# A change to a kernel

A Trainium2 kernel in raw Bass. Each change is traced through the code before it is run; then its result is given, and at the end why.

## The inputs

From the reference program:

~~~python
D_MODEL = 1024
BATCH = 1
SEQ = 512
DEPTH = 1
CHUNK = 64
N_MEM = 256
EPS = 1e-6
A_HEADS = 16
A_KV_HEADS = 2
A_HEAD_DIM = 64
A_GROUP = A_HEADS // A_KV_HEADS
WINDOW = 128
WIN_CHUNKS = WINDOW // CHUNK
KEY_SPAN = WIN_CHUNKS * CHUNK
REL_BUCKETS = 32
REL_MAX_DIST = WINDOW
X_HEADS = 4
X_HEAD_DIM = 128
POOL_WINDOWS = (2, 4, 8, 16)
POOL_GROUPS = len(POOL_WINDOWS)
POOL_GROUP_DIM = 128
POOL_WIDTH = POOL_GROUPS * POOL_GROUP_DIM
N_BRANCH = 3
D_FF = -(-8 * D_MODEL // 768) * 256
A_Q = A_HEADS * A_HEAD_DIM
A_KV = A_KV_HEADS * A_HEAD_DIM
X_Q = X_HEADS * X_HEAD_DIM
IN_COLS = A_Q + 2 * A_KV + X_Q + POOL_WIDTH + N_BRANCH * D_MODEL
kernel_name = "hybrid_swa_sink_pool_memxattn_block"
_drawn_inputs = setup_inputs
def setup_inputs(seed: int = 0) -> dict:
    key = jax.random.key(seed)
    ks = jax.random.split(key, 24)
    f32 = jnp.float32
    def nrm(k, shape, fan_in):
        return jax.random.normal(k, shape, f32) * (fan_in ** -0.5)
    def gain(k, shape):
        return jnp.ones(shape, f32) + 0.02 * jax.random.normal(k, shape, f32)
    L = DEPTH
    return {
        "x": jax.random.normal(ks[0], (BATCH, SEQ, D_MODEL), f32),
        "mem": jax.random.normal(ks[1], (BATCH, N_MEM, D_MODEL), f32),
        "norm_mix_pre": gain(ks[2], (L, D_MODEL)),
        "norm_mix_post": gain(ks[3], (L, D_MODEL)),
        "norm_mem": gain(ks[4], (L, D_MODEL)),
        "w_in": nrm(ks[5], (L, D_MODEL, IN_COLS), D_MODEL),
        "rel_bias": 0.1 * jax.random.normal(ks[6], (REL_BUCKETS, A_HEADS), f32),
        "attn_sinks": 0.5 * jax.random.normal(ks[7], (L, A_HEADS), f32),
        "w_mem_kv": nrm(ks[8], (L, D_MODEL, 2 * X_Q), D_MODEL),
        "w_pool_map": nrm(ks[9], (L, POOL_GROUPS, POOL_GROUP_DIM, POOL_GROUP_DIM), POOL_GROUP_DIM),
        "pool_scale": gain(ks[10], (L, POOL_WIDTH)),
        "w_branch_a": nrm(ks[11], (L, A_Q, D_MODEL), A_Q),
        "w_branch_x": nrm(ks[12], (L, X_Q, D_MODEL), X_Q),
        "w_branch_p": nrm(ks[13], (L, POOL_WIDTH, D_MODEL), POOL_WIDTH),
        "w_out": nrm(ks[14], (L, D_MODEL, D_MODEL), D_MODEL),
        "norm_ffn_pre": gain(ks[15], (L, D_MODEL)),
        "norm_ffn_post": gain(ks[16], (L, D_MODEL)),
        "w_ffn_gate": nrm(ks[17], (L, D_MODEL, D_FF), D_MODEL),
        "w_ffn_up": nrm(ks[18], (L, D_MODEL, D_FF), D_MODEL),
        "w_ffn_down": nrm(ks[19], (L, D_FF, D_MODEL), D_FF),
    }
def setup_inputs(seed=0):
    import zlib
    import numpy as np
    out = dict(_drawn_inputs(seed))
    spreads = {}
    factors = {'norm_mix_pre': 3.073,
     'norm_mix_post': 3.653,
     'norm_mem': 8.0,
     'rel_bias': 14.997,
     'attn_sinks': 64.0,
     'pool_scale': 9.841,
     'norm_ffn_pre': 3.447,
     'norm_ffn_post': 51.976}
    for name, (base, spread) in spreads.items():
        noise = np.random.default_rng([zlib.crc32(name.encode()), seed]).standard_normal(out[name].shape)
        drawn = base * np.exp(spread * noise) if base else spread * noise
        out[name] = __import__('jax').numpy.asarray(drawn.astype(out[name].dtype))
    for name, factor in factors.items():
        out[name] = (out[name] * factor).astype(out[name].dtype)
    return out
~~~

## The kernel

This version passes the check below. Parts that the changes do not touch are left out, as marked.

~~~python
import math
from contextlib import ExitStack
import numpy as np
import concourse.bass as bass
from concourse import mybir
F32 = mybir.dt.float32
F32R = mybir.dt.float32r
BF16 = mybir.dt.bfloat16
ALU = mybir.AluOpType
ACT = mybir.ActivationFunctionType
AX_X = mybir.AxisListType.X
P = 128
SEQ, D, N_MEM = 512, 1024, 256
TT, MT, KT = SEQ // P, N_MEM // P, D // P
# ... lines 15 to 18 left out
X_HEADS = 4
# ... lines 20 to 29 left out
QX_COL = V_COL + P
PIN_COL = QX_COL + X_HEADS * P
GATE_COL = PIN_COL + 4 * P
A_UNITS = GROUPS * NC_
X_UNITS = X_HEADS * 2
UNITS = A_UNITS + X_UNITS
KB = 1024
# ... lines 37 to 44 stand in the diff
def bucket_ranges():
    rel = np.arange(-(KEYS - 1), CHUNK)[::-1]
    nb, n = REL_BUCKETS // 2, np.abs(rel)
    exact = nb // 2
    large = exact + (np.log(np.maximum(n, 1) / exact) / np.log(KEYS / exact) * (nb - exact)).astype(np.int32)
    ids = (rel > 0) * nb + np.where(n < exact, n, np.minimum(large, nb - 1))
    cuts = [0] + [i for i in range(1, len(ids)) if ids[i] != ids[i - 1]] + [len(ids)]
    return [(a, b, int(ids[a])) for a, b in zip(cuts, cuts[1:])]
def products():
    return [("P1", "A11", "B11", "A"), ("P2", "A12", "B21", "B"), ("P6", "S2", "T2", "A"), ("P5", "S1", "T1", "C"),
            ("P7", "S3", "T3", "A"), ("P4", "A22", "T4", "D"), ("P3", "S4", "B22", "C")]
def plan():
# ... lines 57 to 68 left out
    first = steps.index([("pin", 0)])
# ... lines 70 to 73 left out
    for c, at in ((1, n - 2), (0, n - 6)):
# ... lines 75 to 79 left out
def encoder_block(nc, x, mem, g_mix_pre, g_mix_post, g_mem, w_in, rel_bias, sinks, w_mem_kv, w_pool_map,
# ... lines 81 to 87 left out
    at_stream = {g: n for n, g in enumerate(stream)}
# ... lines 89 to 99 left out
    def sb(name, kb, shape, dt=F32):
        return nc.alloc_sbuf_tensor_at(name, shape, dt, offset=BASE + int(kb * KB))
    raw = [sb(f"raw{i}", 8 * i, [P, 2, 1024]) for i in range(2)]
# ... lines 103 to 133 left out
    part = sb("part", 200, [P, SEQ])
# ... lines 135 to 139 left out
    h2 = {}
    for i, b in enumerate(("B11", "B21", "B12", "B22")):
        h2[b] = [sb(f"{b}_{part}", 148 + 8 * i + 4 * m, [P, 4, 2 * P], F32R) for m, part in enumerate(("hi", "lo"))]
    for i, b in enumerate(("T1", "T2", "T3", "T4")):
        h2[b] = [sb(f"{b}_{part}", 40 + 8 * i + 4 * m, [P, 4, 2 * P], F32R) for m, part in enumerate(("hi", "lo"))]
    y = [sb(f"y{i}", 180 + 4 * i, [P, D]) for i in range(2)]
    g_ffn_pre_b = sb("g_ffn_pre_b", 188, [P, D])
# ... lines 147 to 160 stand in the diff
    wd_hi = [sb(f"wd_hi{k}", a, [P, D], F32R) for k, a in enumerate(down_at)]
    wd_lo = [sb(f"wd_lo{k}", a + 4, [P, D], F32R) for k, a in enumerate(down_at)]
    down_f_at = [164, 168] + op_at
    NF = len(down_f_at)
    df_hi = [sb(f"df_hi{k}", a, [P, SEQ], F32R) for k, a in enumerate(down_f_at)]
    df_lo = [sb(f"df_lo{k}", a + 2, [P, SEQ], F32R) for k, a in enumerate(down_f_at)]
# ... lines 167 to 186 left out
    denom = [small(f"denom{i}", [P, 4]) for i in range(2)]
    inv_denom = [small(f"inv_denom{i}", [P, 4]) for i in range(2)]
    assert small_at[0] <= 207.8
    rel_dram = nc.dram_tensor("rel_scratch", [A_HEADS, 192], F32, kind="Internal").ap()
    NORM_MEM, NORM_X, NORM_MIX, NORM_POST = 0, MT, MT + TT, MT + 3 * TT
# ... lines 192 to 198 stand in the diff
            return bk(2 * PAIR_OF[t] + h)
        scores = pair[2]
        def sem(name):
            return ctx.enter_context(nc.semaphore(name))
        raw_in = [sem(f"raw_in{i}") for i in range(2)]
        mem_loaded = [sem(f"mem_loaded{i}") for i in range(MT)]
        x_loaded = [sem(f"x_loaded{i}") for i in range(TT)]
        x_again = [sem(f"x_again{i}") for i in range(TT)]
        gain_loaded = {n: sem(f"gain_{n}") for n in ("mem", "pre", "post", "ffn_pre", "ffn_post")}
        rel_loaded, rel_built, rel_saved, bias_loaded = (sem(n) for n in ("rel_loaded", "rel_built", "rel_saved", "bias_loaded"))
        smalls_loaded = sem("smalls_loaded")
        consts_ready, pads_ready, warmed = sem("consts_ready"), sem("pads_ready"), sem("warmed")
        ones_ready, gain_spread, gain_copied = sem("ones_ready"), sem("gain_spread"), sem("gain_copied")
        pool_chain, vec_chain = sem("pool_chain"), sem("vec_chain")
        weights_hi, weights_split, half_split = sem("weights_hi"), sem("weights_split"), sem("half_split")
        squares_summed, rstd_ready = sem("squares_summed"), sem("rstd_ready")
        rows_normed, rows_turned, turned_hi, turned_split = (sem(n) for n in ("rows_normed", "rows_turned", "turned_hi", "turned_split"))
        tile_full, tile_copied, tile_merged = sem("tile_full"), sem("tile_copied"), sem("tile_merged")
        scores_full, scores_read, neg_max_ready, exps_done = (sem(n) for n in ("scores_full", "scores_read", "neg_max_ready", "exps_done"))
        probs_ready, probs_turned, probsT_ready = (sem(n) for n in ("probs_ready", "probs_turned", "probsT_ready"))
        o_full, o_hi_done, o_split = sem("o_full"), sem("o_hi_done"), sem("o_split")
        pool_diff_ready, map_hi_done = sem("pool_diff_ready"), sem("map_hi_done")
        sigmoid_ready, mixed_ready, mrg_hi_done, mrg_split = (sem(n) for n in ("sigmoid_ready", "mixed_ready", "mrg_hi_done", "mrg_split"))
# ... lines 222 to 228 stand in the diff
        w_in_v = w_in.rearrange("(k p) n -> p k n", p=P)
        w_mem_v = w_mem_kv.rearrange("(k p) n -> p k n", p=P)
        gate_v, up_v = (w.rearrange("(k p) n -> p k n", p=P) for w in (w_gate, w_up))
        wa_v = w_branch_a.rearrange("(k p) n -> p k n", p=P)
        wp_v, wx_v = (w.rearrange("(k p) n -> p k n", p=P) for w in (w_branch_p, w_branch_x))
        def chunk_halves(first):
            kind, n = first
# ... lines 236 to 267 left out
        def wait_split_free(eng, s):
            kind, n = stream[s]
            if kind == "step" and n >= 3:
                eng.wait_ge(tile_full, step_end[n - 3])
            elif kind == "out" and n < 4:
                eng.wait_ge(tile_full, tile_no[("gate", 23)] + 1)
            elif kind == "out":
                eng.wait_ge(tile_full, len(tiles))
                eng.wait_ge(mrg_split, KT)
            elif kind == "ffn" and n < 3:
                eng.wait_ge(tile_full, len(tiles))
# ... lines 279 to 287 stand in the diff
            if s % 2 == 0:
                eng.wait_ge(raw_in[s // 2 % 2], 32 * (s // 4 + 1))
            wait_split_free(eng, s)
            eng.activation(split_at(s)[0], raw_view(s), ACT.Copy).then_inc(weights_hi, 1)
        def split_lo(eng, s):
            eng.wait_ge(weights_hi, s + 1)
            hi, lo = split_at(s)
            eng.tensor_tensor(lo, raw_view(s), hi.bitcast(F32), ALU.subtract).then_inc(weights_split, 1)
# ... lines 296 to 309 left out
        def turned_at(e, hi):
            t, h = (e // 2, e % 2) if e < 2 * MT else (e // 2 - MT, e % 2)
            dst = ((memT_hi, memT_lo) if e < 2 * MT else (hT_hi, hT_lo))[0 if hi else 1]
            return dst[:, 4 * h:4 * h + 4, P * t:P * t + P]
        def as4(v):
            return v.rearrange("p (j q) -> p j q", j=4)
        E_MEM, E_X = 2 * MT, 2 * MT + 2 * TT
        E_MV, E_V = E_X + 2, E_X + 4
        FFN0 = at_stream[("ffn", 0)]
        UP, GATE = FFN0 // 2 % 2, 1 - FFN0 // 2 % 2
        def whole_chunk(i):
# ... lines 321 to 335 stand in the diff
        @block.sync
        def _(sp):
            chunks = len(stream) // 2
            def load_chunk(c):
                if c >= 2:
                    sp.wait_ge(weights_split, 2 * c - 2)
                for h, src in enumerate(chunk_halves(stream[2 * c])):
                    dst = raw[c % 2][:, h, :]
                    if len(src.shape) == 3:
                        dst = dst.rearrange("p (k n) -> p k n", k=4)
                    sp.dma_start(dst, src).then_inc(raw_in[c % 2], 16)
            for m in range(MT):
                sp.dma_start(mem_in[:, m, :], mem[P * m:P * m + P, :]).then_inc(mem_loaded[m], 16)
            sp.dma_start(g_mem_b[:, :], row_bcast(g_mem)).then_inc(gain_loaded["mem"], 16)
            load_chunk(0)
            load_chunk(1)
            for t in range(TT):
                sp.dma_start(x_in[:, t, :], x[P * t:P * t + P, :]).then_inc(x_loaded[t], 16)
# ... lines 354 to 356 left out
            sp.dma_start(scale_p[:, :], pool_scale).then_inc(smalls_loaded, 16)
            for c in range(2, 6):
                load_chunk(c)
            sp.dma_start(w_map[:, :, :], w_pool_map.rearrange("g c d -> c g d")).then_inc(smalls_loaded, 16)
            sp.wait_ge(rel_built, 1)
            sp.dma_start(rel_dram, rel_row[:, :]).then_inc(rel_saved, 16)
            for i in range(4 * GROUPS):
                if i % 3 == 0:
                    load_chunk(6 + i // 3)
                if i == 0:
                    sp.wait_ge(rel_saved, 16)
# ... lines 368 to 372 left out
            last_out = at_stream[("out", KT - 1)] // 2
            for c in range(9, last_out + 1):
                load_chunk(c)
            sp.wait_ge(tile_full, len(tiles))
            for t in range(TT):
                sp.dma_start(x1[:, t, :], x[P * t:P * t + P, :]).then_inc(x_again[t], 16)
            sp.dma_start(g_post_b[:, :], row_bcast(g_mix_post)).then_inc(gain_loaded["post"], 16)
# ... lines 380 to 408 stand in the diff
            for t in range(TT):
                for h in range(2):
                    sp.wait_ge(result_ready, 2 * t + h + 1)
                    sp.dma_start(out[P * t:P * t + P, 512 * h:512 * h + 512], x1[:, t, 512 * h:512 * h + 512])\
                      .then_inc(stored, 16)
            sp.wait_ge(stored, 32 * TT)
        @block.gpsimd
        def _(pool):
# ... lines 417 to 443 left out
            pool.wait_ge(rows_turned, E_V)
# ... lines 445 to 447 left out
            for g, w in enumerate(POOL_WINDOWS):
# ... lines 449 to 453 left out
                while d < w:
                    nxt = pooled[2 + n % 2]
                    link(pool.tensor_tensor(nxt[:, PAD:], cur[:, PAD:], cur[:, PAD - d:PAD + SEQ - d], ALU.add))
                    cur, d, n = nxt, 2 * d, n + 1
                diff = pooled[2 + n % 2]
                link(pool.tensor_scalar(diff[:, PAD:], cur[:, PAD:], 1.0 / w, 0.0, ALU.mult, ALU.add))
                link(pool.tensor_tensor(diff[:, PAD:PAD + w - 1], cur[:, PAD:PAD + w - 1], inv_count[:, 0:w - 1], ALU.mult))
                pool.tensor_tensor(diff[:, PAD:], diff[:, PAD:], src[:, PAD:], ALU.subtract).then_inc(pool_diff_ready, 1)
# ... lines 462 to 489 stand in the diff
            return pooled[2 + (g + 1) % 2]
        @block.scalar
        def _(act):
            act.dma_start(gain_row[:, :], ap(g_mix_pre, 0, [[D, 1], [1, D]])).then_inc(gain_loaded["pre"], 16)
# ... lines 494 to 501 left out
            def turn_hi(e):
                act.wait_ge(rows_turned, e + 1)
                act.activation(turned_at(e, True), as4(bk(4 + e % 4)), ACT.Copy).then_inc(turned_hi, 1)
            def probsT_copy(u):
# ... lines 506 to 508 left out
                act.activation(probsT[:, :, :], as4(bk(6)), ACT.Copy).then_inc(probsT_ready, 1)
# ... lines 510 to 526 left out
            def o_hi(u):
                act.wait_ge(o_full, u + 1)
                act.activation(o_at(u, True), o_psum(u), ACT.Copy).then_inc(o_hi_done, 1)
            def take(t):
# ... lines 531 to 534 left out
                if kind == "mem":
                    dst = mk[:, i, :] if i < X_HEADS else mvT[:, i - X_HEADS, :]
# ... lines 537 to 613 left out
            def h2_hi(t):
                for h in range(2):
                    act.wait_ge(rows_turned, E_V + 2 * t + h + 1)
# ... lines 617 to 622 left out
            for t in range(TT):
                if t >= 1:
                    h2_hi(t - 1)
                act.wait_ge(out_full, t + 1)
                for h in range(2):
                    mean_square(row_bank(t, h), NORM_MIX + 2 * t, square1[:, 0:512], h)
                act.wait_ge(x1_ready, t + 1)
                mean_square(x1[:, t, :], NORM_MIX + 2 * t + 1, square1[:, :])
                if t < 3:
# ... lines 632 to 708 stand in the diff
            for t in range(TT):
                for h in range(2):
                    act.wait_ge(down_full, 2 * t + h + 1)
                    mean_square(row_bank(t, h), NORM_POST + t, square1[:, 0:512], h)
        @block.vector
        def _(dve):
# ... lines 715 to 719 left out
            def norm_rows(dst, src, n, gain):
                dve.wait_ge(rstd_ready, n + 1)
                dve.scalar_tensor_tensor(out=dst, in0=src, scalar=rstd[:, n:n + 1], in1=gain, op0=ALU.mult,
                                         op1=ALU.mult).then_inc(rows_normed, 1)
            def turn_lo(e):
                dve.wait_ge(turned_hi, e + 1)
                dve.tensor_tensor(turned_at(e, False), as4(bk(4 + e % 4)), turned_at(e, True).bitcast(F32),
                                  ALU.subtract).then_inc(turned_split, 1)
# ... lines 728 to 781 left out
            def merge(t):
# ... lines 783 to 790 left out
                dst = mixed[j % 2] if kind == "a" else part
# ... lines 792 to 810 left out
            hi, lo = split_at(0)
# ... lines 812 to 821 left out
            for s in range(NS):
# ... lines 823 to 852 left out
                if s == 11:
                    for e in range(E_X, E_V):
                        dve.wait_ge(rows_turned, e + 1)
                        if e < E_MV:
                            dst = mv[:, e - E_X, :, :]
                        else:
                            dst = v_c[:, 4 * (e - E_MV):4 * (e - E_MV) + 4, :]
                        dve.tensor_copy(dst, as4(bk(4 + e % 4))).then_inc(turned_split, 1)
# ... lines 861 to 866 left out
            def gained(t, h, n, number, y=y):
                dve.wait_ge(squares_summed, norm_part[n] + h + 1)
                dve.tensor_tensor(y[t % 2][:, 512 * h:512 * h + 512], row_bank(t, h),
                                  g_post_b[:, 512 * h:512 * h + 512], ALU.mult).then_inc(rows_gained, 1)
                dve.wait_ge(rows_gained, number)
# ... lines 872 to 874 left out
            def h2_lo(t):
                for h in range(2):
                    dve.wait_ge(turned_hi, E_X + 2 * t + h + 1)
                    dve.tensor_tensor(h2_at(t, h, False), as4(row_bank(t, h)), h2_at(t, h, True).bitcast(F32),
                                      ALU.subtract).then_inc(turned_split, 1)
# ... lines 880 to 884 left out
            for t in range(TT):
# ... lines 886 to 888 left out
                if t >= 2:
                    dve.wait_ge(rows_turned, E_V + 2 * t - 2)
                for h in range(2):
                    gained(t, h, NORM_MIX + 2 * t, 2 * t + h + 1)
                dve.wait_ge(rstd_ready, NORM_MIX + 2 * t + 1)
                add_rows(t, NORM_MIX + 2 * t, 0, D).then_inc(x1_ready, 1)
                if t < 3:
                    split_lo(dve, done)
# ... lines 897 to 911 stand in the diff
                hi, lo = h2[b]
                dve.wait_ge(t_hi_done, number)
# ... lines 914 to 985 stand in the diff
            dve.wait_ge(gain_loaded["ffn_post"], 16)
            for t in range(TT):
                if t >= 2:
                    dve.wait_ge(result_ready, 2 * t - 2)
                for h in range(2):
                    gained(t, h, NORM_POST + t, 2 * TT + 2 * t + h + 1, y_post)
# ... lines 992 to 995 left out
        def _(pe):
            def three(dst, whi, wlo, xhi, xlo, first, last, swap=False, onto=False):
                pairs = [(whi, xhi), (whi, xlo), (wlo, xhi)]
                if swap:
                    pairs = [(xhi, whi), (xhi, wlo), (xlo, whi)]
                for n, (a, b) in enumerate(pairs):
                    ins = pe.matmul(dst, a, b, start=first and n == 0, stop=last and n == 2,
                                    skip_group_check=onto)
                return ins
            def turn_to(dst, src):
                for i in range(4):
                    ins = pe.transpose(dst[:, P * i:P * i + P], src[:, P * i:P * i + P], ident[:, :])
                ins.then_inc(rows_turned, 1)
            def turn_rows(src, e):
                pe.wait_ge(rows_normed, e // 2 + 1)
                if E_MEM <= e:
                    pe.wait_ge(turned_split, e - 3)
                turn_to(bk(4 + e % 4), src)
            def tile(t, s, midway=None):
                kind, i = t
                n = tile_no[t]
                dst = bk(n % 4)
# ... lines 1018 to 1027 left out
                whi, wlo = w_hi[s % 3], w_lo[s % 3]
# ... lines 1029 to 1034 left out
                if kind == "mem":
                    xhi, xlo, dst = memT_hi, memT_lo, dst[:, 0:N_MEM]
                elif kind in ("a", "p", "x"):
                    xhi, xlo = {"a": (oa_hi, oa_lo), "p": (op_hi, op_lo), "x": (ox_hi, ox_lo)}[kind]
                else:
                    xhi, xlo = hT_hi, hT_lo
# ... lines 1041 to 1061 left out
            def unit_scores(u):
# ... lines 1063 to 1067 left out
                if kind == "a":
                    pe.wait_ge(tile_copied, copied_no[("q", 4 * a + 3)])
                    for pr in range(4):
                        lo = 64 * (pr // 2)
# ... lines 1072 to 1074 left out
                else:
                    pe.wait_ge(tile_copied, copied_no[("qx", a)])
                    for i in range(2):
                        at = P * (2 * b + i)
                        ins = pe.matmul(scores[:, i, 0:N_MEM], qx[:, a, at:at + P], mk[:, a, :], start=True, stop=True)
                ins.then_inc(scores_full, 1)
            def unit_turn(u):
# ... lines 1082 to 1084 left out
                for i in range(4):
                    dst = i if u < A_UNITS else 2 * (i % 2) + i // 2
# ... lines 1087 to 1116 left out
            for s in range(NS):
# ... lines 1118 to 1130 left out
                if s == 10:
                    pe.wait_ge(tile_copied, copied_no[("v", 0)])
                    for m in range(MT):
# ... lines 1134 to 1137 left out
                        ins.then_inc(rows_turned, 1)
                    for half in range(2):
                        e = E_MV + half
                        pe.wait_ge(turned_split, e - 3)
# ... lines 1142 to 1144 left out
                        ins.then_inc(rows_turned, 1)
            def turn_h2(t):
                pe.wait_ge(rows_normed, MT + TT + t + 1)
                for h in range(2):
                    turn_to(row_bank(t, h), y[t % 2][:, 512 * h:512 * h + 512])
            for t in range(TT):
                if t == 1:
                    pe.wait_ge(tile_merged, merged_no[tiles[-1]])
                for k in range(KT):
                    if t == 0:
                        pe.wait_ge(weights_split, at_stream[("out", k)] + 1)
# ... lines 1156 to 1162 left out
                ins.then_inc(out_full, 1)
            def ffn_part(e, half):
                for k in range(KT):
                    xhi, xlo = h2[f"B{k // 4 + 1}{half + 1}"]
# ... lines 1167 to 1169 left out
            for i in range(4):
                if i == 3:
                    turn_h2(TT - 1)
                pe.wait_ge(weights_split, FFN0 + i + 1)
                pe.wait_ge(turned_split, E_V + (4 if i < 2 else 6))
                ffn_part(i, 0)
            pe.wait_ge(turned_split, E_V + 8)
# ... lines 1177 to 1206 stand in the diff
            with pe.Fori(2, PAIRS + 1) as j:
                for m in range(OPS):
                    product(j, m, False)
            def down(t, k, halves=(0, 1)):
                s = k % ND
                for h in halves:
                    ins = three(row_bank(t, h), wd_hi[s][:, 512 * h:512 * h + 512], wd_lo[s][:, 512 * h:512 * h + 512],
                                df_hi[k % NF][:, P * t:P * t + P], df_lo[k % NF][:, P * t:P * t + P],
                                k == 0, k == FT - 1, swap=True)
                return ins
            for k in range(FT - TAIL):
# ... lines 1218 to 1225 stand in the diff
                for h in range(2):
                    for k in range(FT - TAIL, FT):
                        if t == 0 and h == 0:
                            pe.wait_ge(weights_split, at_stream[("down", k)] + 1)
                            pe.wait_ge(f_split, k + 1)
                        ins = down(t, k, (h,))
# ... lines 1232 to 1257 left out
~~~

## The check

Each version is built for the chip and then run in the instruction-level simulator with its race detector on. The run must end, and the outputs must be finite and agree with the reference within bounds. A version can fail by a data race, a semaphore race, a deadlock, NaN or inf, wrong values, a read of memory that it has not written, or a refusal by the build. The simulator fills memory that was never written with NaN and refuses most reads of bytes that still belong to an earlier tile.

## Change 1, to the kernel above

~~~diff
--- before.py
+++ after.py
@@ -37,8 +37,8 @@
 PAIR_OF = (2, 0, 1, 3)
 DOWN_ORDER = (0, 1, 3, 2)
 PAIRS = FT // 2 - 1
-OPS = 14
-SLOTS = 7
+OPS = 7
+SPLIT_ORDER = (0, 1, 3, 2, 4, 5, 6)
 WARM_UP = (30, 0, 3)
 X_AFTER = (2, 3, 5, 6)
 TAIL = 8
@@ -147,14 +147,12 @@
     f = sb("f", 84, [P, FT, SEQ])
     plain = {b: sb(f"{b}_f32", 112 + 4 * i, [P, 4, 2 * P]) for i, b in enumerate(("B11", "B21", "B12", "B22"))}
     plain |= {b: sb(f"{b}_f32", 96 + 4 * i, [P, 4, 2 * P]) for i, b in enumerate(("T1", "T2", "T3", "T4"))}
-    sums = {b: sb(b, 180 + 4 * i, [P, 4, 2 * P]) for i, b in enumerate(("S1", "S2", "S3", "S4"))}
+    sums = [sb("sum_odd", 180, [P, 4, 2 * P]), sb("sum_even", 184, [P, 4, 2 * P])]
     op_at = [72, 76, 80, 16, 20, 24, 28]
-    op_slot = [[sb(f"op{i}_{part}", a + 2 * m, [P, 4, P], F32R) for m, part in enumerate(("hi", "lo"))]
-               for i, a in enumerate(op_at)]
-    up_out = [sb(f"up_out{i}", 32 + 2 * i, [P, SEQ]) for i in range(2)]
-    gate_out = [sb(f"gate_out{i}", 36 + 2 * i, [P, SEQ]) for i in range(2)]
-    kept = {u: [sb(f"{u}_{i}", 196 + 2 * n + i, [P, 2 * P]) for i in range(2)] for n, u in enumerate(("U1", "U2", "U3"))}
-    silu = [sb(f"silu{i}", 144 + 2 * i, [P, SEQ]) for i in range(2)]
+    op_slot = [[sb(f"op{i}_{part}", a, [P, 4, 2 * P], F32R) for a, part in zip(at, ("hi", "lo"))]
+               for i, at in enumerate(((72, 76), (80, 16), (20, 24), (28, 188)))]
+    up_out, gate_out = sb("up_out", 32, [P, 2, SEQ]), sb("gate_out", 36, [P, 2, SEQ])
+    kept = {u: sb(u, 196 + 2 * n, [P, 2, 2 * P]) for n, u in enumerate(("U1", "U2", "U3"))}
     y_post = [sb(f"y_post{i}", 32 + 4 * i, [P, D]) for i in range(2)]
     down_at = [180, 188, 148, 156, 48, 40, 56, 64, 172]
     ND = len(down_at)
@@ -192,7 +190,8 @@
     norm_parts = [1] * NORM_MIX + [2, 1] * TT + [2] * TT
     norm_part = [sum(norm_parts[:n]) for n in range(len(norm_parts))]
     with ExitStack() as ctx:
-        pair = [ctx.enter_context(nc.psum_tensor(f"pair{i}", [P, 2, SEQ], F32)) for i in range(4)]
+        banks = ctx.enter_context(nc.psum_tensor("banks", [P, 8, SEQ], F32))
+        pair = [banks[:, 2 * i:2 * i + 2, :] for i in range(4)]
         def bk(i):
             return pair[i // 2][:, i % 2, :]
         def row_bank(t, h):
@@ -222,7 +221,8 @@
         out_full, rows_gained, x1_ready = sem("out_full"), sem("rows_gained"), sem("x1_ready")
         ffn_full, silu_ready, f_ready, f_hi_done, f_split = (sem(n) for n in ("ffn_full", "silu_ready", "f_ready", "f_hi_done", "f_split"))
         plain_ready, t_hi_done, t_split = sem("plain_ready"), sem("t_hi_done"), sem("t_split")
-        up_in, gate_in, sums_ready = sem("up_in"), sem("gate_in"), sem("sums_ready")
+        block_in = {b: sem(f"{b}_in") for b in ("A11", "A12", "A21", "A22")}
+        sums_ready = sem("sums_ready")
         ops_hi, ops_split, product_done = sem("ops_hi"), sem("ops_split"), sem("product_done")
         kept_ready, blocks_out, silu_done = sem("kept_ready"), sem("blocks_out"), sem("silu_done")
         down_used, down_full, result_ready, stored = (sem(n) for n in ("down_used", "down_full", "result_ready", "stored"))
@@ -279,9 +279,12 @@
             elif kind == "ffn" and n == 3:
                 eng.wait_ge(out_full, TT)
             elif kind == "down" and n < 2:
-                eng.wait_ge(ops_split, OPS * (PAIRS - 1) + (8 if n == 0 else 14))
+                if n == 0:
+                    eng.wait_ge(ops_split, OPS * PAIRS)
+                else:
+                    eng.wait_ge(product_done, OPS * (PAIRS - 1) + 4)
             elif kind == "down" and n < ND:
-                eng.wait_ge(product_done, OPS * (PAIRS - 1) + 2 * n - 2)
+                eng.wait_ge(product_done, OPS * (PAIRS - 1) + n - 1)
             elif kind == "down":
                 eng.wait_ge(down_used, n - ND + 1)
         def split_hi(eng, s):
@@ -321,15 +324,17 @@
             return raw[i][:, :, :].rearrange("p a (k c) -> p (a k) c", c=2 * P)
         def block_of(name):
             if name[0] == "S":
-                return sums[name][:, :, :]
+                return sums[(int(name[1]) + 1) % 2][:, :, :]
             k = 4 * (int(name[2]) - 1)
             return whole_chunk(UP if name[1] == "1" else GATE)[:, k:k + 4, :]
         def op_source(m):
-            return block_of(products()[m // 2][1])[:, :, P * (m % 2):P * (m % 2) + P]
-        def bank_of(name, i):
-            return bk("ABCD".index(name) + (4 if i == 0 else 0))
-        def f_tile(n):
-            return f[:, bass.ds(n, 1), :].rearrange("p a b -> p (a b)")
+            return block_of(products()[m][1])
+        def op_number(j, m):
+            return OPS * j - OPS + SPLIT_ORDER.index(m) + 1
+        def both(name):
+            return banks[:, "ABCD".index(name)::4, 0:2 * P]
+        def f_pair(j):
+            return f[:, bass.ds(2 * j, 2), :]
         def h2_at(t, h, hi):
             return h2[f"B{h + 1}{t // 2 + 1}"][0 if hi else 1][:, :, P * (t % 2):P * (t % 2) + P]
         block = ctx.enter_context(nc.Block())
@@ -380,29 +385,33 @@
             sp.dma_start(g_ffn_pre_b[:, :], row_bcast(g_ffn_pre)).then_inc(gain_loaded["ffn_pre"], 16)
             for c in range(FFN0 // 2, FFN0 // 2 + 2):
                 load_chunk(c)
-            def load_columns(v, chunk, signal, j):
-                for h in range(2):
-                    sp.dma_start(raw[chunk][:, h, :].rearrange("p (k n) -> p k n", k=4),
-                                 v[:, 4 * h:4 * h + 4, bass.ds(2 * P * j, 2 * P)]).then_inc(signal, 16)
+            def load_block(name, j):
+                v, chunk = (up_v, UP) if name[1] == "1" else (gate_v, GATE)
+                h = int(name[2]) - 1
+                sp.dma_start(raw[chunk][:, h, :].rearrange("p (k n) -> p k n", k=4),
+                             v[:, 4 * h:4 * h + 4, bass.ds(2 * P * j, 2 * P)]).then_inc(block_in[name], 16)
             sp.wait_ge(weights_split, FFN0 + 2)
-            load_columns(up_v, UP, up_in, 1)
+            load_block("A11", 1)
+            load_block("A12", 1)
             sp.wait_ge(weights_split, FFN0 + 4)
-            load_columns(gate_v, GATE, gate_in, 1)
+            load_block("A21", 1)
+            load_block("A22", 1)
             with sp.Fori(2, PAIRS + 1) as j:
+                sp.wait_ge(sums_ready, 4 * j - 5)
+                load_block("A21", j)
+                load_block("A11", j)
                 sp.wait_ge(sums_ready, 4 * j - 4)
-                sp.wait_ge(ops_split, OPS * j - 2 * OPS + 4)
-                load_columns(up_v, UP, up_in, j)
-                sp.wait_ge(ops_split, OPS * j - 2 * OPS + 12)
-                load_columns(gate_v, GATE, gate_in, j)
+                load_block("A12", j)
+                sp.wait_ge(ops_split, OPS * j - 2 * OPS + 6)
+                load_block("A22", j)
             sp.wait_ge(f_ready, 2)
             sp.dma_start(g_post_b[:, :], row_bcast(g_ffn_post)).then_inc(gain_loaded["ffn_post"], 16)
             first_down = at_stream[("down", 0)] // 2
             for c in range(first_down, chunks):
                 if c == first_down:
                     sp.wait_ge(sums_ready, 4 * PAIRS)
-                    sp.wait_ge(ops_split, OPS * (PAIRS - 1) + 4)
                 elif c == first_down + 1:
-                    sp.wait_ge(ops_split, OPS * (PAIRS - 1) + 12)
+                    sp.wait_ge(ops_split, op_number(PAIRS, 5))
                 else:
                     sp.wait_ge(weights_split, 2 * c - 2)
                 load_chunk(c)
@@ -462,28 +471,12 @@
             for n in range(NORM_MIX, NORM_POST):
                 inverse_rms(n)
             pool.wait_ge(out_full, TT)
-            pool.wait_ge(turned_split, E_V + 4)
-            for b in ("B11", "B21"):
-                hi, lo = h2[b]
-                pool.tensor_tensor(plain[b][:, :, :], hi[:, :, :].bitcast(F32), lo[:, :, :].bitcast(F32), ALU.add)\
-                    .then_inc(plain_ready, 1)
-            def weight_sums(j, first=False):
-                for n, (out_, a, op, b) in enumerate((("S1", "A21", ALU.add, "A22"), ("S2", "S1", ALU.subtract, "A11"),
-                                                      ("S3", "A11", ALU.subtract, "A21"), ("S4", "A12", ALU.subtract, "S2"))):
-                    if n == 0:
-                        pool.wait_ge(gate_in, 32 * j)
-                    if n == 1:
-                        pool.wait_ge(up_in, 32 * j)
-                        pool.wait_ge(sums_ready, 4 * j - 3)
-                    if n == 3:
-                        pool.wait_ge(sums_ready, 4 * j - 2)
-                    if not first:
-                        pool.wait_ge(ops_split, OPS * j - 2 * OPS + (8, 6, 10, 14)[n])
-                    pool.tensor_tensor(sums[out_][:, :, :], block_of(a), block_of(b), op).then_inc(sums_ready, 1)
-            pool.wait_ge(rows_turned, E_V + 2 * TT)
-            weight_sums(1, first=True)
-            with pool.Fori(2, PAIRS + 1) as j:
-                weight_sums(j)
+            for t in (1, 2):
+                pool.wait_ge(turned_split, E_V + 2 * t + 2)
+                for h in range(2):
+                    b = f"B{h + 1}{t // 2 + 1}"
+                    pool.tensor_tensor(plain[b][:, :, P * (t % 2):P * (t % 2) + P], h2_at(t, h, True).bitcast(F32),
+                                       h2_at(t, h, False).bitcast(F32), ALU.add).then_inc(plain_ready, 1)
             for n in range(NORM_POST, NORM_POST + TT):
                 inverse_rms(n)
         def diff_at(g):
@@ -632,77 +625,83 @@
                     split_hi(act, done)
                     done += 1
             def operand_hi(j, m):
-                name = products()[m // 2][1]
-                if name == "A11":
-                    act.wait_ge(up_in, 32 * j)
-                elif name[0] == "S":
+                name = products()[m][1]
+                if name[0] == "A":
+                    act.wait_ge(block_in[name], 16 * j)
+                else:
                     act.wait_ge(sums_ready, 4 * j - 4 + int(name[1]))
-                act.activation(op_slot[m % SLOTS][0][:, :, :], op_source(m), ACT.Copy).then_inc(ops_hi, 1)
-            def t_hi(b):
+                act.activation(op_slot[m % 4][0][:, :, :], op_source(m), ACT.Copy).then_inc(ops_hi, 1)
+            def t_hi(b, n):
+                act.wait_ge(plain_ready, n)
                 act.activation(h2[b][0][:, :, :], plain[b][:, :, :], ACT.Copy).then_inc(t_hi_done, 1)
-            def keep(u, i):
-                act.activation(kept[u][i][:, :], bank_of("A", i)[:, 0:2 * P], ACT.Copy).then_inc(kept_ready, 1)
-            def silu_gate(j, i):
-                act.wait_ge(blocks_out, 8 * j - 3 + i)
-                act.activation(gate_out[i][:, :], gate_out[i][:, :], ACT.Silu).then_inc(silu_done, 1)
+            def plain_copy(t):
+                act.wait_ge(out_full, TT)
+                for h in range(2):
+                    act.wait_ge(turned_split, E_V + 2 * t + h + 1)
+                    act.activation(plain[f"B{h + 1}{t // 2 + 1}"][:, :, P * (t % 2):P * (t % 2) + P], as4(row_bank(t, h)),
+                                   ACT.Copy).then_inc(plain_ready, 1)
+            def keep(u):
+                act.activation(kept[u][:, :, :], both("A"), ACT.Copy).then_inc(kept_ready, 1)
+            def silu_gate(j):
+                act.wait_ge(blocks_out, 4 * j - 1)
+                act.activation(gate_out[:, :, :], gate_out[:, :, :], ACT.Silu).then_inc(silu_done, 1)
             def down_f_hi(k):
-                if k < 2:
-                    act.wait_ge(product_done, 1)
-                elif k < NF:
-                    act.wait_ge(product_done, OPS * (PAIRS - 1) + 6 + k)
-                else:
+                if 2 <= k < NF:
+                    act.wait_ge(product_done, OPS * PAIRS)
+                elif k >= NF:
                     act.wait_ge(down_used, k - NF + 1)
                 act.wait_ge(f_ready, k + 1)
                 act.activation(df_hi[k % NF][:, :], f[:, k, :], ACT.Copy).then_inc(f_hi_done, 1)
             split_hi(act, done)
             done += 1
-            act.wait_ge(out_full, TT)
-            for m in range(3):
-                operand_hi(1, m)
+            plain_copy(0)
             h2_hi(TT - 1)
-            act.wait_ge(plain_ready, 6)
-            t_hi("T2")
-            act.wait_ge(ffn_full, 1)
+            plain_copy(TT - 1)
+            operand_hi(1, 0)
+            operand_hi(1, 1)
+            t_hi("T2", 10)
+            operand_hi(1, 2)
+            t_hi("T1", 9)
+            act.wait_ge(ffn_full, 3)
+            act.activation(gate_out[:, 0, :], bk(2), ACT.Silu).then_inc(silu_ready, 1)
             operand_hi(1, 3)
-            t_hi("T1")
-            act.wait_ge(ffn_full, 3)
-            act.activation(silu[0][:, :], bk(2), ACT.Silu).then_inc(silu_ready, 1)
-            operand_hi(1, 4)
             act.wait_ge(ffn_full, 4)
-            act.activation(silu[1][:, :], bk(3), ACT.Silu).then_inc(silu_ready, 1)
-            operand_hi(1, 5)
-            act.wait_ge(plain_ready, 8)
-            t_hi("T3")
-            t_hi("T4")
+            act.activation(gate_out[:, 1, :], bk(3), ACT.Silu).then_inc(silu_ready, 1)
+            t_hi("T3", 11)
+            t_hi("T4", 12)
             def pair_of_tiles(j, first=False, last=False):
-                for n in range(OPS):
-                    if n > 0:
-                        act.wait_ge(product_done, OPS * j - OPS + n)
-                    elif not first:
-                        act.wait_ge(product_done, OPS * j - OPS)
-                    if n in (1, 2):
-                        keep("U1", n - 1)
-                    elif n in (5, 6):
-                        if not first:
-                            act.wait_ge(blocks_out, 8 * j - 14 + n)
-                        keep("U2", n - 5)
-                    elif n in (9, 10):
-                        keep("U3", n - 9)
-                    if n < 8:
-                        operand_hi(j, n + 6)
-                    elif not last:
-                        operand_hi(j + 1, n - 8)
-                    elif n in (8, 10):
-                        split_hi(act, at_stream[("down", (n - 8) // 2)])
-                    elif n in (9, 11):
-                        down_f_hi((n - 9) // 2)
-                    if n == 13:
-                        silu_gate(j, 0)
-                silu_gate(j, 1)
+                if not first:
+                    operand_hi(j, 3)
+                    act.wait_ge(product_done, OPS * j - OPS)
+                    operand_hi(j, 2)
+                act.wait_ge(product_done, OPS * j - OPS + 1)
+                if not first:
+                    act.wait_ge(blocks_out, 4 * j - 7)
+                keep("U1")
+                operand_hi(j, 4)
+                act.wait_ge(product_done, OPS * j - OPS + 2)
+                operand_hi(j, 5)
+                act.wait_ge(product_done, OPS * j - OPS + 3)
+                if not first:
+                    act.wait_ge(blocks_out, 4 * j - 4)
+                keep("U2")
+                operand_hi(j, 6)
+                act.wait_ge(product_done, OPS * j - OPS + 5)
+                keep("U3")
+                if not last:
+                    operand_hi(j + 1, 0)
+                    act.wait_ge(product_done, OPS * j - OPS + 6)
+                    operand_hi(j + 1, 1)
+                else:
+                    split_hi(act, at_stream[("down", 0)])
+                    down_f_hi(0)
+                    split_hi(act, at_stream[("down", 1)])
+                silu_gate(j)
             pair_of_tiles(1, first=True)
             with act.Fori(2, PAIRS) as j:
                 pair_of_tiles(j)
             pair_of_tiles(PAIRS, last=True)
+            down_f_hi(1)
             for k in range(2, FT):
                 split_hi(act, at_stream[("down", k)])
                 down_f_hi(k)
@@ -897,15 +896,20 @@
                     done += 1
                 norm_rows(y[t % 2][:, :], x1[:, t, :], NORM_MIX + 2 * t + 1, g_ffn_pre_b[:, :])
             def operand_lo(j, m):
-                hi, lo = op_slot[m % SLOTS]
-                dve.wait_ge(ops_hi, OPS * j - OPS + m + 1)
+                hi, lo = op_slot[m % 4]
+                dve.wait_ge(ops_hi, op_number(j, m))
                 dve.tensor_tensor(lo[:, :, :], op_source(m), hi[:, :, :].bitcast(F32), ALU.subtract).then_inc(ops_split, 1)
-            def plain_of(b):
-                hi, lo = h2[b]
-                dve.tensor_tensor(plain[b][:, :, :], hi[:, :, :].bitcast(F32), lo[:, :, :].bitcast(F32), ALU.add)\
-                   .then_inc(plain_ready, 1)
+            def weight_sum(j, n):
+                out_, a, op, b = (("S1", "A21", ALU.add, "A22"), ("S2", "S1", ALU.subtract, "A11"),
+                                  ("S3", "A11", ALU.subtract, "A21"), ("S4", "A12", ALU.subtract, "S2"))[n - 1]
+                for name in (a, b):
+                    if name[0] == "A":
+                        dve.wait_ge(block_in[name], 16 * j)
+                    else:
+                        dve.wait_ge(sums_ready, 4 * j - 4 + int(name[1]))
+                dve.tensor_tensor(block_of(out_), block_of(a), block_of(b), op).then_inc(sums_ready, 1)
             def t_sum(t, a, b, number):
-                dve.wait_ge(plain_ready, number - 1)
+                dve.wait_ge(plain_ready, number)
                 dve.tensor_tensor(plain[t][:, :, :], plain[a][:, :, :], plain[b][:, :, :], ALU.subtract)\
                    .then_inc(plain_ready, 1)
             def t_lo(b, number):
@@ -914,72 +918,77 @@
                 dve.tensor_tensor(lo[:, :, :], plain[b][:, :, :], hi[:, :, :].bitcast(F32), ALU.subtract).then_inc(t_split, 1)
             def first_f(i):
                 dve.wait_ge(silu_ready, i + 1)
-                dve.tensor_tensor(f[:, i, :], silu[i][:, :], bk(i), ALU.mult).then_inc(f_ready, 1)
-            def block_out(i, dst, half, bank, u):
-                dve.tensor_tensor(dst[i][:, 2 * P * half:2 * P * half + 2 * P], bank_of(bank, i)[:, 0:2 * P],
-                                  kept[u][i][:, :], ALU.add).then_inc(blocks_out, 1)
-            def f_out(j, i):
-                dve.wait_ge(silu_done, 2 * j - 1 + i)
-                dve.wait_ge(blocks_out, 8 * j - 1 + i)
-                dve.tensor_tensor(f_tile(2 * j + i), up_out[i][:, :], gate_out[i][:, :], ALU.mult).then_inc(f_ready, 1)
+                dve.tensor_tensor(f[:, i, :], gate_out[:, i, :], bk(i), ALU.mult).then_inc(f_ready, 1)
+            def block_out(dst, half, bank, u):
+                dve.tensor_tensor(dst[:, :, 2 * P * half:2 * P * half + 2 * P], both(bank), kept[u][:, :, :], ALU.add)\
+                   .then_inc(blocks_out, 1)
+            def f_out(j):
+                dve.wait_ge(silu_done, j)
+                dve.tensor_tensor(f_pair(j), up_out[:, :, :], gate_out[:, :, :], ALU.mult).then_inc(f_ready, 2)
             def down_f_lo(k):
                 dve.wait_ge(f_hi_done, k + 1)
                 dve.tensor_tensor(df_lo[k % NF][:, :], f[:, k, :], df_hi[k % NF][:, :].bitcast(F32), ALU.subtract)\
                    .then_inc(f_split, 1)
             split_lo(dve, done)
             done += 1
-            for m in range(3):
-                operand_lo(1, m)
             h2_lo(TT - 1)
-            dve.wait_ge(turned_split, E_V + 2 * TT)
-            dve.wait_ge(plain_ready, 2)
-            plain_of("B12")
-            plain_of("B22")
-            t_sum("T1", "B12", "B11", 5)
-            t_sum("T2", "B22", "T1", 6)
+            t_sum("T1", "B12", "B11", 8)
+            t_sum("T2", "B22", "T1", 9)
+            operand_lo(1, 0)
+            operand_lo(1, 1)
             t_lo("T2", 1)
-            operand_lo(1, 3)
-            t_sum("T3", "B22", "B12", 7)
-            t_sum("T4", "B21", "T2", 8)
+            weight_sum(1, 1)
+            weight_sum(1, 2)
+            t_sum("T3", "B22", "B12", 9)
+            t_sum("T4", "B21", "T2", 10)
+            operand_lo(1, 2)
             t_lo("T1", 2)
             first_f(0)
-            operand_lo(1, 4)
+            operand_lo(1, 3)
             first_f(1)
-            operand_lo(1, 5)
             t_lo("T3", 3)
             t_lo("T4", 4)
-            def pair_of_tiles(j, last=False):
-                for n in range(OPS):
-                    if n in (3, 4):
-                        dve.wait_ge(product_done, OPS * j - OPS + n)
-                        dve.wait_ge(f_ready, 2 * j - 4 + n)
-                        block_out(n - 3, up_out, 0, "B", "U1")
-                    elif n in (9, 10):
-                        dve.wait_ge(kept_ready, 6 * j - 10 + n)
-                        block_out(n - 9, gate_out, 1, "C", "U3")
-                    elif n in (11, 12):
-                        dve.wait_ge(product_done, OPS * j - OPS + n)
-                        block_out(n - 11, gate_out, 0, "D", "U3")
-                    elif n == 13:
-                        dve.wait_ge(product_done, OPS * j - OPS + n)
-                        block_out(0, up_out, 1, "C", "U2")
-                    if n < 8:
-                        operand_lo(j, n + 6)
-                    elif not last:
-                        operand_lo(j + 1, n - 8)
-                    elif n in (8, 10):
-                        split_lo(dve, at_stream[("down", (n - 8) // 2)])
-                    elif n in (9, 11):
-                        down_f_lo((n - 9) // 2)
-                    if n == 13:
-                        f_out(j, 0)
-                dve.wait_ge(product_done, OPS * j)
-                block_out(1, up_out, 1, "C", "U2")
-                f_out(j, 1)
-            pair_of_tiles(1)
+            def pair_of_tiles(j, first=False, last=False):
+                if not first:
+                    weight_sum(j, 2)
+                    dve.wait_ge(product_done, OPS * j - OPS)
+                    block_out(up_out, 1, "C", "U2")
+                    operand_lo(j, 3)
+                    operand_lo(j, 2)
+                weight_sum(j, 3)
+                if not first:
+                    f_out(j - 1)
+                dve.wait_ge(product_done, OPS * j - OPS + 2)
+                dve.wait_ge(kept_ready, 3 * j - 2)
+                dve.wait_ge(f_ready, 2 * j)
+                block_out(up_out, 0, "B", "U1")
+                operand_lo(j, 4)
+                weight_sum(j, 4)
+                operand_lo(j, 5)
+                operand_lo(j, 6)
+                dve.wait_ge(kept_ready, 3 * j)
+                block_out(gate_out, 1, "C", "U3")
+                if not last:
+                    operand_lo(j + 1, 0)
+                    dve.wait_ge(product_done, OPS * j - OPS + 6)
+                    block_out(gate_out, 0, "D", "U3")
+                    weight_sum(j + 1, 1)
+                    operand_lo(j + 1, 1)
+                else:
+                    split_lo(dve, at_stream[("down", 0)])
+                    dve.wait_ge(product_done, OPS * j - OPS + 6)
+                    block_out(gate_out, 0, "D", "U3")
+                    down_f_lo(0)
+                    split_lo(dve, at_stream[("down", 1)])
+                    dve.wait_ge(product_done, OPS * j)
+                    block_out(up_out, 1, "C", "U2")
+                    dve.wait_ge(blocks_out, 4 * j)
+                    f_out(j)
+            pair_of_tiles(1, first=True)
             with dve.Fori(2, PAIRS) as j:
                 pair_of_tiles(j)
             pair_of_tiles(PAIRS, last=True)
+            down_f_lo(1)
             for k in range(2, FT):
                 split_lo(dve, at_stream[("down", k)])
                 down_f_lo(k)
@@ -1177,30 +1186,31 @@
             for i in range(4):
                 ffn_part(i, 1).then_inc(ffn_full, 1)
             def product(j, m, first):
-                name, a, b, bank = products()[m // 2]
-                i = m % 2
-                pe.wait_ge(ops_split, OPS * j - OPS + m + 1)
-                if first and name == "P1" and i == 1:
-                    pe.wait_ge(f_ready, 1)
-                if first and name == "P2" and i == 1:
-                    pe.wait_ge(f_ready, 2)
+                name, a, b, bank = products()[m]
+                pe.wait_ge(ops_split, op_number(j, m))
                 if not first and name == "P1":
-                    pe.wait_ge(kept_ready, 6 * j - 7 + i)
+                    pe.wait_ge(kept_ready, 3 * j - 3)
+                if not first and name == "P2":
+                    pe.wait_ge(blocks_out, 4 * j - 7)
                 if not first and name == "P5":
-                    pe.wait_ge(blocks_out, 8 * j - 9 + i)
+                    pe.wait_ge(blocks_out, 4 * j - 4)
                 if name == "P6":
-                    pe.wait_ge(kept_ready, 6 * j - 5 + i)
+                    pe.wait_ge(kept_ready, 3 * j - 2)
                 if name == "P7":
-                    pe.wait_ge(kept_ready, 6 * j - 3 + i)
+                    pe.wait_ge(kept_ready, 3 * j - 1)
                 if name == "P3":
-                    pe.wait_ge(blocks_out, 8 * j - 5 + i)
+                    pe.wait_ge(blocks_out, 4 * j - 2)
                 if first and b[0] == "T":
                     pe.wait_ge(t_split, ("T2", "T1", "T3", "T4").index(b) + 1)
-                (whi, wlo), (xhi, xlo) = op_slot[m % SLOTS], h2[b]
+                (whi, wlo), (xhi, xlo) = op_slot[m % 4], h2[b]
                 fresh = name not in ("P6", "P7", "P3")
-                for k in range(4):
-                    ins = three(bank_of(bank, i)[:, 0:2 * P], whi[:, k, :], wlo[:, k, :], xhi[:, k, :], xlo[:, k, :],
-                                fresh and k == 0, k == 3, onto=not fresh)
+                for i in (1, 0):
+                    if first and i == 0 and name in ("P1", "P2"):
+                        pe.wait_ge(f_ready, 1 if name == "P1" else 2)
+                    for k in range(4):
+                        ins = three(bk("ABCD".index(bank) + 4 * i)[:, 0:2 * P], whi[:, k, P * i:P * i + P],
+                                    wlo[:, k, P * i:P * i + P], xhi[:, k, :], xlo[:, k, :],
+                                    fresh and k == 0, k == 3, onto=not fresh)
                 ins.then_inc(product_done, 1)
             for m in range(OPS):
                 product(1, m, True)
@@ -1218,8 +1228,10 @@
                 pe.wait_ge(weights_split, at_stream[("down", k)] + 1)
                 pe.wait_ge(f_split, k + 1)
                 for n, t in enumerate(DOWN_ORDER):
-                    if k == 0:
-                        pe.wait_ge(blocks_out, 8 * PAIRS - 2 + max(n - 1, 0))
+                    if k == 0 and n == 0:
+                        pe.wait_ge(kept_ready, 3 * PAIRS)
+                    if k == 0 and n == 2:
+                        pe.wait_ge(blocks_out, 4 * PAIRS)
                     ins = down(t, k)
                 ins.then_inc(down_used, 1)
             for t in range(TT):
~~~

### Trace

1. Hunks in order.
 - Constants: `OPS` 14 to 7, `SLOTS` removed, `SPLIT_ORDER` added.
 - SBUF: two `sums` (180, 184 KiB). Four `op_slot` pairs of 4+4 KiB at (72,76), (80,16), (20,24), (28,188). `up_out` 32, `gate_out` 36, `kept` 196 to 202; `silu` at 144 goes.
 - PSUM: one `banks` tensor, pairs become slices.
 - Semaphores: `block_in[A11..A22]` replaces `up_in` and `gate_in`.
 - `wait_split_free`, `op_number`, `both`, `f_pair`: new counts and views.
 - SP: `load_block` per quarter.
 - Pool: weight sums leave; four half-size plain copies remain.
 - ACT: `plain_copy`, fused `keep`, `silu_gate`, new opening order.
 - DVE: `weight_sum`, fused `block_out` and `f_out`.
 - PE: seven products, each over i = 1, 0; new first `down` waits.

2. Sizes and shapes. `[P,4,2*P]` F32 is 4 KiB, so the new slots span 72..84, 16..32 and 188..192. `both("A")` is `banks[:, 0::4, 0:256]`, banks 0 and 4, shape [128,2,256]; "D" is banks 3 and 7. `kept` and the halves of `up_out` have the same shape. Partitions come from dim 0, and each fused read has one PSUM input, as the Trainium skill's PSUM page requires of VectorE. `f_pair(10)` covers tiles 20 and 21, with FT = 22. These close.

3. Does `plain_ready` count out? Pool gives 2+2 for t = 1, 2; ACT gives 2+2 for t = 0, 3. `t_sum("T1",...,8)` raises it to 9, T2 to 10, T3 to 11, T4 to 12. ACT waits 10, 9, 11, 12. All are met.

4. Do the two sum slots hold? `(int(name[1]) + 1) % 2` puts S1 and S3 at 180, S2 and S4 at 184. S3 overwrites S1 after `operand_lo(j,3)`; S4 overwrites S2 after S3 has read it and `operand_lo(j,2)` has run. For j = 1, `operand_lo(1,2)` waits `ops_hi` 4, so both ACT reads are complete. The slots start as `y0` and `y1`, whose last transposes lie behind `h2_lo(TT - 1)`'s `turned_hi` wait. Closed.

5. Can `SPLIT_ORDER` hang the first trip? ACT issues 0, 1, 2, then 3 after `ffn_full` 3. DVE's `operand_lo(1,2)` waits for `op_number(1,2)` = 4, so it blocks until `operand_hi(1,3)`. ACT gets there because the four `ffn_part(i, 1)` increments need only `turned_split` and weights already split. DVE then goes on, and PE product 2 waits `ops_split` 4, which arrives. No cycle.

6. Steady slot reuse, j = 2. `operand_hi(2,0)` overwrites m=4's slot after `product_done` 5; `operand_hi(2,1)` overwrites m=5's after 6. `operand_hi(2,3)` follows 6, past m=3 of trip 1. `operand_hi(2,2)` waits 7, freeing m=6's. The last trip, j = 10, prepares no operand for trip 11. Raw quarters: A11 and A21 reload at `sums_ready` 3, after S3 has read both and op 0 is split; A12 at 4; A22 at `ops_split` 6, which is m=5, the A22 operand. These hold.

7. The opening is different. The passing ACT code put operands 0, 1, 2 into slots at 72, 76, 80 straight after `out_full`. It then ran:
 `act.wait_ge(ffn_full, 1)`, `operand_hi(1, 3)`, `t_hi("T1")`.
 The third operand slot after 80 was at 16; T1 is at 40. Slots at 20 and 24 followed `ffn_full` 3 and 4.
 The new code runs `operand_hi(1, 1)`, `t_hi("T2", 10)`, `operand_hi(1, 2)`, `t_hi("T1", 9)`, and only then `act.wait_ge(ffn_full, 3)`. Slot 1's low half is 16..20, written by DVE's `operand_lo(1, 1)`. Slot 2's high half is 20..24, written by ACT.

8. What lives at 16..24 then? `tile` uses `w_hi[s % 3], w_lo[s % 3]`: three pairs, and each split stream item is half of a raw chunk, [128,1024] F32, so 4+4 KiB a pair and 24 KiB in all. Their addresses are in omitted lines. `raw` ends at 16, and the FFN buffers from 16 to 40 amount to exactly 24 KiB. `wait_split_free` admits `ffn` items 0, 1, 2 when all tiles are done, the moment when these three pairs become free; item 3 alone waits `out_full`. So the printed waits point to FFN items 0..2 in the three pairs at 16..40. The `split_at` line itself is not printed.

9. Could another wait order the new writes after PE's FFN reads? DVE reaches `operand_lo(1, 1)` through `h2_lo(3)`, `plain_ready` 8 and `ops_hi` 2. `plain_ready` comes from Pool and ACT after `out_full` and `turned_split`; `ops_hi` from ACT after `block_in`, which follows `weights_split` of FFN0+2 and no PE read. No `ffn_full` is in that chain. PE starts `ffn_part(i, 1)` only at `turned_split` E_V+8, raised by `h2_lo(3)` itself. So PE reads the first FFN pair for half 1 while DVE and ACT, a few instructions later, write 16..24. Nothing orders them.

10. Could the dropped `ffn_full` 1 have been mere pacing? Between it and the wait for 3 stand only the writes to 16 and to 40. Both places now lose it, so whichever it guarded is exposed. `gate_out` at 36 and slot 3 at 28 still follow `ffn_full` 3, which fits a layout with later FFN items there.

11. Remaining counts: `keep("U2")` waits `blocks_out` 4j-4, and `down` waits `kept_ready` 30 and `blocks_out` 40 before the banks it reuses. `silu_gate(10)` waits 39, after both gate blocks. They agree.

12. Weighing: semaphore totals, rotations and fused views close. The lost order between PE's reads of FFN weights and the early operand writes at 16..24 is met first, in the opening before any product. The forecast is an unordered write against a read in SBUF. The residual doubt is the unprinted address of the weight pairs.

Verdict before the run: it fails with a data race (chance of passing: 24 in 100).

### Result

The version failed with a data race.

~~~text
RaceCondition: Single-core race (core 0)
WRITE(op1_lo_150) without proper synchronization with prior op READ(w_hi0_51) which is PE instruction #2236, but this WRITE is only synchronized with PE instructions through #2210.
Prior Instruction I-5447 :  PE Matmult out=[dt.float32@banks_set+256:[[4096, 128], [1, 256]]] in=[dt.float32r@B12_lo_122_set:[[1024, 128], [1, 256]], dt.float32r@w_hi0_51_set:[[1024, 128], [1, 128]]] start_tensor_calc=False stop_tensor_calc=False tile_size=(128, 128) tile_position=(0, 0) 
Current Instruction I-2519 : DVE TensorTensor wait:S[ops_hi]>=2 out=[dt.float32r@op1_lo_150_set:[[1024, 128], [1, 1024]]] in=[dt.float32@raw1_50_set+1024:[[2048, 128], [1, 1024]], dt.float32@op1_hi_149_set:[[1024, 128], [1, 1024]]] op=AluOpType.subtract  update:S[ops_split]++1
~~~

## Trying a fix

Steps 7 to 9 found this fault. The write of `op1_lo` (16 KiB, DVE, after `ops_hi` 2) meets PE #2236's read of `w_hi0`, while the write is ordered only through PE #2210. A repair puts `ffn_full` 1 before `operand_hi(1, 1)`, and `ffn_full` 3 again before `operand_hi(1, 2)` writes 20 KiB.

~~~diff
--- before.py
+++ after.py
@@ -659,9 +659,10 @@
             plain_copy(TT - 1)
             operand_hi(1, 0)
+            act.wait_ge(ffn_full, 1)
             operand_hi(1, 1)
             t_hi("T2", 10)
+            act.wait_ge(ffn_full, 3)
             operand_hi(1, 2)
             t_hi("T1", 9)
-            act.wait_ge(ffn_full, 3)
             act.activation(gate_out[:, 0, :], bk(2), ACT.Silu).then_inc(silu_ready, 1)
             operand_hi(1, 3)
~~~

DVE's write at 16 inherits `ffn_full` 1 through `ops_hi` 2, and ACT's write at 20 follows `ffn_full` 3. PE reaches those increments after `h2_lo(3)`, which needs neither operand, so no cycle arises. Likely only FFN items 0 to 2 occupy 16 to 40. The doubts are that left-out layout, which `gate_out` and slot 3 also rely on, and `f_out(j - 1)`, which has no `blocks_out` wait of its own in the loop. Chance of passing: 82 in 100.

The patched version failed with a data race.

~~~text
RaceCondition: Single-core race (core 0)
WRITE(sum_odd_145) without proper synchronization with prior op READ(sum_odd_145) which is DVE instruction #407, but this WRITE is only synchronized with DVE instructions through #403.
Prior Instruction I-2540 : DVE TensorTensor wait:S[ops_hi]>=3 out=[dt.float32r@op3_lo_154_set:[[1024, 128], [1, 1024]]] in=[dt.float32@sum_odd_145_set:[[1024, 128], [1, 1024]], dt.float32@op3_hi_153_set:[[1024, 128], [1, 1024]]] op=AluOpType.subtract  update:S[ops_split]++1
Current Instruction I-2549 : DVE TensorTensor wait:S[A21_in]>=16 out=[dt.float32@sum_odd_145_set:[[1024, 128], [1, 1024]]] in=[dt.float32@raw1_50_set:[[2048, 128], [1, 1024]], dt.float32@raw0_49_set:[[2048, 128], [1, 1024]]] op=AluOpType.subtract  update:S[sums_ready]++1
~~~

### A second try, on top of the first

The race on `w_hi0` is gone; a fault that it hid shows now. DVE #407, `operand_lo(1, 3)`, reads S1 in `sum_odd`, and `weight_sum(1, 3)` overwrites it with S3. The latest DVE instruction covered is #403, by the count `t_sum("T4", ...)`, reached through `t_hi_done` 4. `A21_in` and `A11_in` at 16 were raised by loads issued earlier, so they order nothing after it. Step 4 took queue order for completion. Moving the sums to DVE dropped Pool's `ops_split` wait. A repair needs DVE to wait for its own `ops_split`. Trip 1 splits 0, 1, 2, 3 and later trips 0, 1, 3, 2, so only the fourth split, `op_number(j, 2)`, covers both orders. That wait also covers `up_out` before `f_out(j - 1)`. S4 is covered by `f_ready` 2j, S1 by the reload of A22, S2 by `sums_ready`.

~~~diff
--- before.py
+++ after.py
@@ -957,4 +957,5 @@
                     operand_lo(j, 3)
                     operand_lo(j, 2)
+                dve.wait_ge(ops_split, op_number(j, 2))
                 weight_sum(j, 3)
                 if not first:
~~~

Before S3, DVE has issued exactly 7j - 3 splits in every trip, so the count is reachable without another engine and brings no deadlock. It covers both operand reads and the last `block_out` before `f_out(j - 1)`. The other reuses of `sum_odd`, `sum_even`, `kept`, `gate_out` and the operand slots recount as ordered. What remains is a hidden order fault late in the kernel or in the left-out FFN and down layout. Chance of passing: 83 in 100.

The patched version passed the check.

The run bears out both orders, but the two `ffn_full` waits were not tested apart, the `ops_split` wait was tested only on top of them, and nothing was run on a chip. The patch cures the fault and keeps the change. It gives up an overlap: `operand_hi(1, 1)` writes at 80, yet it and `t_hi("T2", 10)` now follow `ffn_full` 1, and `t_hi("T1", 9)` follows 3. In "dropped Pool's `ops_split` wait", trip 1 had none (`if not first`): S3 then had its own slot.

## Why change 1 failed

The rule of the first fault, from the message: a write must be synchronised with earlier reads of its bytes. The earlier code first wrote 16 through `operand_hi(1, 3)`, after `act.wait_ge(ffn_full, 1)`.

The second fault falls under the same rule within one queue. The check does not take DVE's program order as completion: a write needs a wait that covers the earlier read, or an explicit drain. Before the change, S1 to S4 stood in four slots at 180 to 192, so S3 overwrote no S1. From trip 2 on, Pool also waited for `ops_split` before each sum. With two slots, S3 takes S1's bytes, and `weight_sum` waits only for its inputs, never for the last reader of its destination.

The skill pages call the engines unsynchronised, so a chip could also feed overwritten weights to PE, depending on timing; not run there. For the write after a read on DVE, no run shows what a chip would do, so the `ops_split` wait is shown only to satisfy the check.

The trace in hindsight. Steps 7 to 9 decided the first fault. Step 7 miscounts in "The third operand slot after 80": in `op_at` the entry at 16 comes directly after 80, as slot 3. Step 4 is false in "after S3 has read it": S3 is A11 minus A21, and S4 itself reads S2. Its "Closed", and step 12's "rotations", missed that S3 had no wait for `operand_lo(j, 3)`; the second run showed it. S4 is held by `f_ready` 2j, after `operand_lo(j, 2)`. Step 8 inferred the unprinted addresses; the message confirms that `w_hi0` overlaps `op1_lo`. The runs leave open whether 20 and 40 needed a wait, since the patched version writes both after `ffn_full` 3.

To carry over. When operand slots are resized or re-paired over buffers still in use, list for each half of each slot its first writer and the wait behind the old owner's last read. A wait that covered one operand number may no longer cover the address. Do the same where two values now share one slot, even if DVE both reads and overwrites it, as here: its program order alone does not pass the check.
